# A change to a kernel

A Trainium2 kernel in raw Bass. Each change is traced through the code before it is run; then its result is given, and at the end why.

## The inputs

From the reference program:

~~~python
D_MODEL = 1024
BATCH = 1
SEQ = 256
DEPTH = 2
GRID_W = 64
N_MIXERS = 4
GROUP_WIDTH = D_MODEL // N_MIXERS
HEAD_DIM = 64
Q_BLOCK = 128
EPS = 1e-6
NA_HEADS = GROUP_WIDTH // HEAD_DIM
NA_WIN_ROWS = 8
NA_WIN_COLS = 16
DIFF_HEADS = GROUP_WIDTH // HEAD_DIM
DIFF_QK_DIM = HEAD_DIM // 2
DIFF_V_DIM = HEAD_DIM
GQA_HEADS = GROUP_WIDTH // HEAD_DIM
GQA_KV_HEADS = GQA_HEADS // 2
ROPE_THETA = 10000.0
MLA_HEADS = GROUP_WIDTH // HEAD_DIM
MLA_Q_LORA = GROUP_WIDTH
MLA_KV_LORA = GROUP_WIDTH // 2
MLA_NOPE_DIM = HEAD_DIM
MLA_ROPE_DIM = HEAD_DIM // 2
MLA_V_DIM = HEAD_DIM
D_FF = -(-8 * D_MODEL // (3 * 256)) * 256
IN_SIZES = (
    NA_HEADS * HEAD_DIM, NA_HEADS * HEAD_DIM, NA_HEADS * HEAD_DIM,
    DIFF_HEADS * 2 * DIFF_QK_DIM, DIFF_HEADS * 2 * DIFF_QK_DIM, DIFF_HEADS * DIFF_V_DIM,
    GQA_HEADS * HEAD_DIM, GQA_KV_HEADS * HEAD_DIM, GQA_KV_HEADS * HEAD_DIM,
    MLA_Q_LORA, MLA_KV_LORA, MLA_ROPE_DIM,
)
IN_WIDTH = sum(IN_SIZES)
DEPTH_2 = 4
def setup_inputs(seed=0):
    out = dict(first_inputs(seed))
    for name, value in second_inputs(seed + 1).items():
        if name != "x":
            out[name + "_2"] = value
    return out
def setup_inputs(seed=0):
    import zlib
    import numpy as np
    out = dict(_drawn_inputs(seed))
    spreads = {}
    factors = {'diff_lambda_q2': 3.659,
     'gqa_q_norm': 7.432,
     'gqa_k_norm': 7.125,
     'mla_q_norm': 6.372,
     'mla_kv_norm': 3.713,
     'ada_b_2': 2.767,
     'norm_gain_2': 3.075,
     'swa_sinks_2': 8.0,
     'gla_b_gate_2': 8.0,
     'gla_head_norm_2': 8.0}
    for name, (base, spread) in spreads.items():
        noise = np.random.default_rng([zlib.crc32(name.encode()), seed]).standard_normal(out[name].shape)
        drawn = base * np.exp(spread * noise) if base else spread * noise
        out[name] = __import__('jax').numpy.asarray(drawn.astype(out[name].dtype))
    for name, factor in factors.items():
        out[name] = (out[name] * factor).astype(out[name].dtype)
    return out
~~~

## The kernel

This version passes the check below. Parts that the changes do not touch are left out, as marked.

~~~python
import math
from contextlib import ExitStack
import numpy as np
import concourse.bass as bass
from concourse import mybir
P = 128
D = 1024
SEQ = 256
NT = SEQ // P
KT = D // P
HD = 64
DFF = 2816
# ... lines 13 to 36 left out
class Plan:
# ... lines 38 to 56 left out
        return self.unit_end.get(h, (None, None))
    def score(self, h):
        return self.begin.get(h)
    def transpose(self, h):
        return self.begin.get(h - 2)
# ... lines 62 to 68 stand in the diff
SWA = Plan([4] * 6, [2] * 8 + [1] * 15 + [2, 2, 1, 2, 2], range(6, 22), [11, 13, 15, 17, 20, 21, 23, 25],
           "00 01 10 02 03 11 12 13", [2, 4, 6, 8, 13, 17, 20, 24], 16)
GLA = Plan([4] * 13, [3, 4, 1] + [1] * 60, [], [45, 46, 49, 50, 52, 53, 55, 57], "00 10 01 11 02 12 03 13")
GLA_LEVEL = {16: 0, 18: 1, 22: 2, 26: 3, 30: 4, 34: 5, 38: 6}
GLA_STATE = {39: 1, 40: 2, 41: 3}
# ... lines 74 to 88 left out
def build(nc, wts, ada, ada_b, x_in, c_row, rel_bias, col1, row1, gain_mix, gain_ffn, col2, row2,
# ... lines 90 to 93 left out
    with ctx:
        def sb(name, shape, dt=f32):
            return ctx.enter_context(nc.sbuf_tensor(name, shape, dt))
        def sem(name):
            return ctx.enter_context(nc.semaphore(name))
# ... lines 99 to 103 left out
        cvec = sb("cvec", [P, D])
# ... lines 105 to 108 left out
        x = sb("x", [P, NT, D])
        rows = sb("rows", [P, NT, D])
        gain = sb("gain", [P, D])
# ... lines 112 to 148 left out
        psu = ctx.enter_context(nc.psum_tensor("psu", [P, 2, 512], f32))
        pso = ctx.enter_context(nc.psum_tensor("pso", [P, 512], f32))
        psm = ctx.enter_context(nc.psum_tensor("psm", [P, 512], f32))
        psy = ctx.enter_context(nc.psum_tensor("psy", [P, 4, 512], f32))
        ps8 = psy[:].rearrange("p b (c n) -> p (b c) n", c=2)
        psy2 = psy[:].rearrange("p (t b) n -> p t (b n)", t=NT)
        dfq, dfk, dfv, naq = (w(512 * i, 512) for i in range(4))
        mcq, gqr, gqT, mv = (w(512 * i, 512) for i in range(4, 8))
# ... lines 157 to 162 left out
        scratch = rows[:].rearrange("p t n -> p (t n)")
# ... lines 164 to 189 left out
        bank_free = sem("bank_free")
# ... lines 191 to 216 left out
        o_evac = sem("o_evac")
# ... lines 218 to 221 left out
        gq_tr = sem("gq_tr")
        gq_lam = sem("gq_lam")
        gqa_ready = sem("gqa_ready")
# ... lines 225 to 322 left out
        def _(sp):
# ... lines 324 to 353 left out
            for t in range(NT):
                sp.wait_ge(out_ready, t + 1)
                sp.dma_start(out[:, t], rows[:, t]).then_inc(stored, 16)
# ... lines 357 to 367 left out
        def _(pool):
# ... lines 369 to 372 left out
            for l in range(DEPTH1):
# ... lines 374 to 377 left out
                if l == 0:
                    pool.wait_ge(h_ready, 8)
                    pool.dma_start(cvec[:], c_row[0].partition_broadcast(P)).then_inc(c_loaded, 16)
                    pool.wait_ge(bank_free, 2)
# ... lines 382 to 397 left out
            pool.wait_ge(o_evac, item0[0] + 16)
# ... lines 399 to 403 left out
            for g4 in range(4):
                pool.dma_start(ada_raw[:, g4 // 2, g4 % 2 * D:(g4 % 2 + 1) * D],
                               fox_rows[g4 * D:(g4 + 1) * D].partition_broadcast(P)).then_inc(fox_row[g4], 16)
# ... lines 407 to 423 left out
            pool.dma_start(nab[:, 0:D], final_gain[0].partition_broadcast(P)).then_inc(gain_loaded, 16)
        mm = nc.tensor.matmul
        def pe_unit_cols(pe, c, bank, n=2):
# ... lines 427 to 491 left out
        def pe_in_quarter(pe, l, c, j, part, b0, kind, q):
# ... lines 493 to 495 left out
            if part == 0:
                pe.wait_ge(lo_done, unit_no(l, c) + 1)
                pe.wait_ge(bank_free, b0 + j - 1)
# ... lines 499 to 506 left out
        def pe_turn(pe, g, m, bank=1):
# ... lines 508 to 512 left out
        def pe_slab_quarter(pe, l, c, s, part, g, first_t=0):
# ... lines 514 to 524 left out
            for ff, half in chunks:
                cols = slice(ff * 1024 + half * 512, ff * 1024 + half * 512 + 512)
                for j, (h, b) in enumerate(((ahi, whi[:, k]), (alo, whi[:, k]), (ahi, wlo[:, k]))):
                    last = mm(psy[:, 2 * t + half, :], h[:, (2 * s + ff) % 4, toks], b[:, cols],
# ... lines 529 to 534 left out
        def act_turn(act, l, c, m, g, bank=1):
# ... lines 536 to 538 left out
            nc.scalar.copy(ahi[:, m % 4], psu[:, bank, 0:SEQ]).then_inc(m_hi, 1)
        def dve_turn(dve, m, g, bank=1):
            dve.wait_ge(m_hi, 8 * g + m + 1)
            nc.vector.tensor_tensor(alo[:, m % 4], psu[:, bank, 0:SEQ], ahi[:, m % 4].bitcast(f32), ALU.subtract).then_inc(m_lo, 1)
        def pe_norm(pe, m, q):
            def turned(kt, t):
                return mm(ps8[:, kt, t * P:(t + 1) * P], x[:, t, kt * P:(kt + 1) * P], rows[:, t, 0:P],
# ... lines 546 to 554 left out
        def pe_ffn(pe, l, c0, n, bo, par):
            def gu(c, i, f, bank):
                pe.wait_ge(lo_done, unit_no(l, c, i) + 1)
                pe.wait_ge(bank_free, bo + f - 1)
                pe_unit_cols(pe, c, bank).then_inc(unit_mm, 1)
            def dn(c, i, s, aslot, last_step=False):
# ... lines 561 to 565 left out
                for t, half, ff in chunks:
                    toks = slice(t * P, t * P + P)
                    cols = slice(ff * 1024 + half * 512, ff * 1024 + half * 512 + 512)
                    for j, (h, b) in enumerate(((ahi, whi[:, k]), (alo, whi[:, k]), (ahi, wlo[:, k]))):
                        last = mm(psy[:, 2 * t + half, :], h[:, aslot + ff, toks], b[:, cols],
# ... lines 571 to 575 left out
            pe.wait_ge(bank_free, bo)
            pe_lead_cols(pe, l, c0, (par, 1 - par), 2 * n + 1)
            for b in range(4):
                mm(fold(psy[:, b, :], 4, P), zeros[:], zeros[:].unsqueeze(1).to_broadcast([P, 4, P]),
# ... lines 580 to 587 left out
        def score_at(plan, k):
            return psy[:, 2] if plan.joint[k] and k % 2 == 1 else psu[:, 0]
# ... lines 590 to 594 left out
        def pe_begin(pe, I0, items, plan, h, first):
# ... lines 596 to 606 left out
            if k is not None and (k % 2 == 0 or not plan.joint[k]):
                heads = items[k:k + 2] if plan.joint[k] else items[k:k + 1]
                if k >= 1:
                    pe.wait_ge(max_ready if items[k - 1]["table"] is not None else p_ready, I0 + k)
                for it in heads:
                    if it["pre"] is not None:
                        pe.wait_ge(*it["pre"])
# ... lines 614 to 621 left out
        def pe_value(pe, I0, items, plan, h):
            k = plan.value(h)
            if k is not None:
                it = items[k]
                pe.wait_ge(pt_ready, I0 + k + 1)
                if k >= 1:
                    pe.wait_ge(o_evac, I0 + k)
                if it["vpre"] is not None:
                    pe.wait_ge(*it["vpre"])
                for t, kc, at in blocks(it):
                    last = mm(psm[:, t * HD:(t + 1) * HD], probT[:, k % 2, at:at + P],
                              it["v"][kc], start=(kc == 0), stop=(kc == 1 or at == P))
                last.then_inc(o_done, 1)
        def pe_mix_turn(pe, I0, plan, h, g):
            m = plan.turn.get(h)
            if m is not None:
                pe.wait_ge(o_evac, I0 + 2 * m + 2)
                pe_turn(pe, g, m)
# ... lines 640 to 649 stand in the diff
            if k is not None:
                act.wait_ge(t_done, I0 + k + 1)
                if k >= 2:
                    act.wait_ge(o_done, I0 + k - 1)
                lo = spans(items[k])[0].start
                nc.scalar.copy(probT[:, k % 2, lo:], pso[:, lo:]).then_inc(pt_ready, 1)
        def act_exp(act, I0, items, plan, h):
            k = plan.score(h)
            if k is not None:
                it = items[k]
                act.wait_ge(max_ready, I0 + k + 1)
                plain = it["table"] is None
# ... lines 662 to 666 left out
                for t, span in enumerate(spans(it)):
                    last = nc.scalar.activation(prob[:, k % 2, span], src[:, span], ACT.Exp, bias=nmax[:, k % 4, t:t + 1],
                                                scale=1.0 if plain else -1.0,
                                                accum_out=psum_[:, k % 4, t:t + 1])
                last.then_inc(p_ready, 1)
        def dve_divide(dve, I0, it, k):
# ... lines 673 to 678 left out
            if it["pair"] == 1:
                nc.vector.tensor_scalar(rsum[:, k % 4], rsum[:, k % 4], lamt[:, 4:5], None, ALU.mult)
                nc.vector.drain()
            o = rows[:, :, it["col"]:it["col"] + HD]
            dst = fold(h32[:, 0, 0:P], NT, HD) if it["pair"] == 1 else o
            last = nc.vector.tensor_tensor(dst, fold(psm[:, 0:P], NT, HD), rsum[:, k % 4].unsqueeze(2).to_broadcast([P, NT, HD]),
                                           ALU.mult)
            if it["pair"] == 1:
                nc.vector.drain()
                last = nc.vector.tensor_tensor(o, o, dst, ALU.subtract)
            last.then_inc(o_evac, 1)
        def dve_negated(dve, I0, it, k, src):
            dve.wait_ge(s_done, I0 + k + 1)
            if it["table"] is None:
# ... lines 693 to 697 left out
            for t, span in enumerate(spans(it)):
                last = nc.vector.tensor_tensor_reduce(prob[:, k % 2, span], src[:, span], it["table"](t), -it["slope"],
# ... lines 700 to 735 left out
        def act_mean(t, half, src, junk, sums, to):
            first = nc.scalar.activation(junk, src, ACT.Square, accum_out=sums)
            nc.scalar.drain()
            if half == 0:
                nc.scalar.activation(mean[:, t:t + 1], sums, ACT.Identity, bias=epsc[:], scale=1.0 / D)
                return first, None
            return first, nc.scalar.activation(to, sums, ACT.Sqrt, bias=mean[:, t:t + 1], scale=1.0 / D)
        CHUNKS = ((0,), (1,), (2, 3), (4, 5), (6, 7))
        def act_sums(act, m):
            for t in range(NT):
                if t == 0 and m <= 2 * DEPTH1:
# ... lines 747 to 750 left out
                    nc.scalar.activation(rows[:, t], x[:, t], ACT.Square, accum_out=ss[:, 2 * t:2 * t + 1])
                    nc.scalar.drain()
                    nc.scalar.activation(sd[:, t:t + 1], ss[:, 2 * t:2 * t + 1], ACT.Sqrt, bias=epsc[:], scale=1.0 / D).then_inc(std_ready, 1)
                    continue
                for half in range(2):
# ... lines 756 to 760 left out
                    _, last = act_mean(t, half, x[:, t, cols], rows[:, t, cols], ss[:, 2 * t + half:2 * t + half + 1], sd[:, t:t + 1])
                last.then_inc(std_ready, 1)
        def act_norm(act, q, scale, bias, between=None):
            for ks in CHUNKS:
                act.wait_ge(tr_done, 8 * q + ks[-1] // 2 * 2 + 2)
                for k in ks:
                    nc.scalar.activation(hw[:, k], ps8[:, k], ACT.Identity, scale=scale[:, k:k + 1],
# ... lines 768 to 792 left out
        def dve_scale(dve, m, t):
# ... lines 794 to 796 left out
            nc.vector.tensor_scalar(rows[:, t, 0:P], ident[:], rs[:, t:t + 1], None, ALU.mult).then_inc(xn_ready, 1)
# ... lines 798 to 807 left out
        def act_post(act, m, l, c):
            for t in range(NT):
                for half in range(2):
                    b = 2 * t + half
                    wait_y(act, m, b, l, c)
                    first, last = act_mean(t, half, psy[:, b], w(3072, 512), ss[:, b:b + 1], sd[:, 2 + t:3 + t])
                    first.then_inc(ysq_ready, 1)
                last.then_inc(ystd_ready, 1)
        def dve_post(dve, m, l, c):
            dve_lo(dve, l, c, quarters=(0, 2))
            dve.wait_ge(gain_loaded, 16 * (m + 1))
            def gained(b):
                cols = slice(b % 2 * 512, b % 2 * 512 + 512)
                dve.wait_ge(ysq_ready, 4 * m + b + 1)
                nc.vector.tensor_tensor(rows[:, b // 2, cols], psy[:, b], gain[:, cols], ALU.mult)
            def update(t):
# ... lines 824 to 826 left out
                for half in range(2):
                    cols = slice(half * 512, half * 512 + 512)
                    nc.vector.scalar_tensor_tensor(out=x[:, t, cols], in0=rows[:, t, cols], scalar=rs[:, 2 + t:3 + t],
# ... lines 830 to 836 left out
        def act_ffn(act, l, c0, n, par):
            def silu(c, i, f, bank):
# ... lines 839 to 841 left out
                nc.scalar.activation(sg[:, bank], psu[:, bank, 0:SEQ], ACT.Silu).then_inc(silu_done, 1)
            act_table(ACT.Silu)
            for f, bank in ((0, par), (1, 1 - par)):
                act.wait_ge(unit_mm, unit_no(l, c0 + f) + 1)
                nc.scalar.activation(sg[:, bank], psu[:, bank, 0:SEQ], ACT.Silu).then_inc(silu_done, 1)
# ... lines 847 to 856 left out
        def dve_ada(dve, a, s, half):
            dve.wait_ge(ada_loaded[half], 16 * (a * STEPS + s + 1))
            for j in range(2):
                tile = ada_raw[:, half, j * D:(j + 1) * D]
# ... lines 861 to 871 left out
        def dve_ffn(dve, l, c0, n, par, a):
            def activations(f, bank, aslot):
                dve.wait_ge(silu_done, n * NF + f + 1)
                nc.vector.tensor_tensor(a32[:, bank], sg[:, bank], psu[:, bank, SEQ:2 * SEQ], ALU.mult).then_inc(bank_free, 1)
# ... lines 876 to 895 left out
        def pe_gate(pe, n, which):
            if which == 0:
                pe.wait_ge(ada_done, STEPS * (n + 1))
            for j in range(KT):
                o = (pso if j < 4 else psm)[:, (j % 4) * P:(j % 4 + 1) * P]
                col = 16 + 24 * which + j
                last = mm(o, mod[:, n, col:col + 1].to_broadcast([P, P]), ident[:], start=True, stop=True)
            last.then_inc(gate_mm, 1)
        def act_gate(act, n, which):
            act.wait_ge(gate_mm, 2 * n + which + 1)
            act.wait_ge(x_ready, 4 + 4 * (2 * (DEPTH1 + n) + which))
            nc.scalar.copy(gain[:, 0:512], pso[:])
            nc.scalar.copy(gain[:, 512:1024], psm[:]).then_inc(gate_bcast, 1)
        def dve_gated(dve, n, which, c):
            dve.wait_ge(gate_bcast, 2 * n + which + 1)
            for t in range(NT):
                for half in range(2):
                    cols = slice(half * 512, half * 512 + 512)
                    wait_y(dve, 2 * (DEPTH1 + n) + which, 2 * t + half, DEPTH1, c)
                    nc.vector.tensor_tensor(rows[:, t, cols], psy[:, 2 * t + half], gain[:, cols], ALU.mult)
                    nc.vector.drain()
                    nc.vector.tensor_tensor(x[:, t, cols], x[:, t, cols], rows[:, t, cols], ALU.add).then_inc(x_ready, 1)
        def dve_columns(dve, n, which):
            nc.vector.scalar_tensor_tensor(out=acol[:, 8 * which:8 * which + 8], in0=mod[:, n, 8 + 24 * which:16 + 24 * which],
                                           scalar=1.0, in1=pcol2[:, 16 * n + 8 * which:16 * n + 8 * which + 8],
                                           op0=ALU.add, op1=ALU.mult).then_inc(acol_ready, 1)
        def item(q, k, v, col, sink=None, nsink=None, pair=None, causal=False, pre=None, vpre=None, table=None, tpre=None, slope=1.0):
            return dict(q=q, k=k, v=v, col=col, sink=sink, nsink=nsink, pair=pair, causal=causal, pre=pre, vpre=vpre,
                        table=table, tpre=tpre, slope=slope)
        def na_table(h):
            return lambda t: fold(nab[:], NT, 4, SEQ)[:, t, h]
        def distance_table(t):
# ... lines 928 to 932 left out
            return lambda t: nab[:, h * P:(h + 1) * P] if t == 0 else ada_raw[:, h // 8, h % 8 * SEQ:(h % 8 + 1) * SEQ]
        def heads1(l):
            out, b0 = [], l * 32
            for c in range(2):
                for kv in range(2):
# ... lines 938 to 951 stand in the diff
                out.append(item(naq[ps, c:c + SEQ], nak[ps, c:c + SEQ],
                                [nav[:, kc * 256 + h * HD:kc * 256 + (h + 1) * HD] for kc in range(2)],
                                512 + h * HD, table=na_table(h), tpre=(na_ready, l + 1),
                                pre=(bank_free, b0 + 9), vpre=(bank_free, b0 + 10)))
            for h in range(4):
# ... lines 957 to 963 stand in the diff
                if t == 0:
                    pe.wait_ge(ml_h, 3 * l + 3)
                    pe.wait_ge(lo_done, unit_no(l, C1_SMALL) + 1)
                ks, toks = part_of(C1_SMALL), slice(t * P, t * P + P)
                for o, kts, base, width in (((psy[:, 2, 0:384] if t == 0 else psu[:, 1, 0:384]), (0, 1), 0, 384),
                                            ((psy[:, 3, :] if t == 0 else psm[:]), (2,), 768, 512)):
# ... lines 970 to 976 left out
            def quarter(j, part):
# ... lines 978 to 980 left out
                if j >= 11:
                    if j == 11 and part in (0, 2):
                        pe.wait_ge(bank_free, b0 + 10)
# ... lines 984 to 989 left out
                if u == 9:
                    pe_lead_quarter(pe, l, j, j, part, "rows", 2 * l, 160)
                else:
                    pe_in_quarter(pe, l, j, at, part, b0, "cols" if u in COLS1 else "rows", 2 * l)
            for h in range(MIX.slots):
# ... lines 995 to 999 left out
                if h == 5:
                    pe.wait_ge(ml_norm, l + 1)
                    for t in range(NT):
                        for k in range(2):
                            nc.tensor.transpose(psy[:, 2, k * SEQ + t * P:k * SEQ + (t + 1) * P],
                                                mcq[:, t * 256 + k * P:t * 256 + (k + 1) * P], ident[:])
                        last = nc.tensor.transpose(psy[:, 3, t * P:(t + 1) * P], mckv[:, t * 160:t * 160 + P], ident[:])
                    last.then_inc(ml_tr, 1)
                if h == 11:
                    pe.wait_ge(gq_rope, l + 1)
# ... lines 1010 to 1016 stand in the diff
                if h in (17, 18, 19, 20):
                    if h == 17:
                        pe.wait_ge(ml_rope, l + 1)
                        pe.wait_ge(gqa_ready, l + 1)
# ... lines 1021 to 1023 left out
                    for hd in (h0, h0 + 1):
                        for t in range(NT):
                            last = nc.tensor.transpose(psy[0:96, 3, hd % 2 * SEQ + t * P:hd % 2 * SEQ + (t + 1) * P],
# ... lines 1027 to 1029 left out
        def act_mix1(act, l):
            I0, items = l * 20, heads1(l)
            dst = {0: (naq, HD ** -0.5), 1: (nak, 1.0), 2: (nav, 1.0), 4: (dfk, 1.0), 5: (dfv, 1.0), 6: (gqr, 1.0), 8: (mcq, 1.0)}
            def evac(j):
                act.wait_ge(unit_mm, unit_no(l, j) + 1)
                if j == C1_SMALL:
                    for t in range(NT):
                        q, kv = (psy[:, 2, 0:384], psy[:, 3]) if t == 0 else (psu[:, 1, 0:384], psm[:])
                        nc.scalar.activation(qf[:, t * 384:(t + 1) * 384], q, ACT.Copy, scale=96 ** -0.5)
                        nc.scalar.copy(fold(kcat, NT, 4, 96)[:, t, :, 0:HD], fold(kv, 4, P)[:, :, 0:HD])
                        last = nc.scalar.copy(fold(mv, NT, 4, HD)[:, t], fold(kv, 4, P)[:, :, HD:P])
                    last.then_inc(ml_evac, 1)
                    return
                u, src = W_IN1[j], psy[:, (j - (j > C1_SMALL)) % 2]
                if u == 3:
                    for c in range(2):
                        last = nc.scalar.activation(dfq[:, c * SEQ:(c + 1) * SEQ], src[:, c * SEQ:(c + 1) * SEQ], ACT.Identity,
                                                    scale=dscale[:, c:c + 1], bias=zcol[:])
                    last.then_inc(bank_free, 1)
                elif u == 7:
                    nc.scalar.copy(fold(gkr, NT, P), fold(src, NT, 256)[:, :, 0:P])
                    nc.scalar.copy(fold(gv, NT, P), fold(src, NT, 256)[:, :, P:256]).then_inc(bank_free, 1)
                elif u == 9:
                    nc.scalar.copy(mckv, src[:, 0:320]).then_inc(bank_free, 1)
                else:
                    nc.scalar.activation(dst[u][0], src, ACT.Copy, scale=dst[u][1]).then_inc(bank_free, 1)
            for h in range(MIX.slots):
# ... lines 1057 to 1063 left out
                if h == 2:
# ... lines 1065 to 1070 left out
                    nc.scalar.activation(sd[:, 0:2], ss[:, 0:2], ACT.Sqrt, bias=epsc[:], scale=1.0 / 256)
                    nc.scalar.activation(sd[:, 2:4], ss[:, 2:4], ACT.Sqrt, bias=epsc[:], scale=1.0 / 128).then_inc(ml_std, 1)
                if h == 5:
                    act.wait_ge(ml_tr, l + 1)
                    for k in range(3):
                        if k == 2:
                            act.wait_ge(ml_h, 3 * l + 1)
                        src = psy[:, 2 + k // 2, k % 2 * SEQ:(k % 2 + 1) * SEQ]
                        nc.scalar.activation(h32[:, k % 2], src, ACT.Identity, scale=pcol[:, l, 16 + k:17 + k], bias=zcol[:])
                        nc.scalar.drain()
                        nc.scalar.copy(ahi[:, k], h32[:, k % 2]).then_inc(ml_hi, 1)
                if h == 7:
                    act.wait_ge(gq_sum, l + 1)
                    nc.scalar.activation(gs[:, 1, 0:12], gs[:, 0, 0:12], ACT.Sqrt, bias=epsc[:], scale=1.0 / HD).then_inc(gq_std, 1)
                    nc.scalar.activation(lamt[:, 2:4], lamt[:, 0:2], ACT.Exp).then_inc(gq_lam, 1)
                if h == 8 and l == 0:
                    act.wait_ge(c_loaded, 16)
                    nc.scalar.activation(cvec[:], cvec[:], ACT.Silu).then_inc(c_ready, 1)
# ... lines 1089 to 1101 stand in the diff
                if h in MIX.turn:
                    act_turn(act, l, C1_O, MIX.turn[h], l)
                if h == 33:
                    act_table(ACT.Sqrt)
                if j is not None and j < 14:
                    act_hi(act, l, j + SPLIT)
        def dve_mix1(dve, l):
# ... lines 1109 to 1119 left out
            def head_sums():
                dve.wait_ge(bank_free, l * 32 + 4)
# ... lines 1122 to 1128 left out
                nc.vector.tensor_reduce(out=gs[:, 0, 0:8], in_=fold(qs, 8, HD), op=ALU.add, axis=AX.X)
                nc.vector.tensor_reduce(out=gs[:, 0, 8:12], in_=fold(ks, 4, HD), op=ALU.add, axis=AX.X)
                nc.vector.tensor_reduce(out=lamt[:, 0:2], in_=fold(scratch[:, 1536:1600], 2, 32), op=ALU.add,
                                        axis=AX.X).then_inc(gq_sum, 1)
            def head_norm():
# ... lines 1134 to 1136 left out
                for src, n, at in ((gqr, 8, 0), (gkr, 4, 8)):
                    v = fold(src, n, HD)
                    nc.vector.tensor_tensor(v, v, gs[:, 2, at:at + n].unsqueeze(2).to_broadcast([P, n, HD]), ALU.mult)
                nc.vector.drain()
                for src, n, gn in ((gqr, 8, "gq"), (gkr, 4, "gk")):
                    v = fold(src, n, HD)
                    nc.vector.tensor_tensor(v, v, prow[:, ROW1[gn][0]:ROW1[gn][1]].unsqueeze(1).to_broadcast([P, n, HD]), ALU.mult)
# ... lines 1144 to 1153 left out
            def latent_rope():
# ... lines 1155 to 1167 left out
                    a, b = slice(16 * i, 16 * i + 16), slice(16 - 16 * i, 32 - 16 * i)
                    nc.vector.tensor_tensor(kv_[:, :, a], kr[:, :, b], ms[:, :, a], ALU.mult)
                nc.vector.drain()
                nc.vector.tensor_tensor(qr, u, v, ALU.add)
                nc.vector.tensor_tensor(kr, ku, kv_, ALU.add)
# ... lines 1173 to 1179 stand in the diff
                nc.vector.drain()
                nc.vector.tensor_tensor(fold(sq, NT, 256), dh, dh, ALU.mult)
                nc.vector.tensor_scalar(gain64, prow[:, 0:64], prow[:, 321:322], None, ALU.mult)
                nc.vector.drain()
                nc.vector.tensor_reduce(out=gs[:, 0, 0:8], in_=fold(sq, 8, HD), op=ALU.add, axis=AX.X).then_inc(sub_sum, 1)
            def sub_norm():
# ... lines 1186 to 1188 left out
                nc.vector.tensor_tensor(dh4, dh4, fold(gs[:, 2, 0:8], NT, 4).unsqueeze(3).to_broadcast([P, NT, 4, HD]), ALU.mult)
                nc.vector.drain()
                nc.vector.tensor_tensor(dh4, dh4, gain64.unsqueeze(1).unsqueeze(1).to_broadcast([P, NT, 4, HD]),
                                        ALU.mult).then_inc(mix_ready, 1)
            for h in range(MIX.slots):
# ... lines 1194 to 1200 left out
                if h == 7:
                    head_sums()
                if h == 8:
                    head_norm()
                if h == 9:
# ... lines 1206 to 1214 stand in the diff
                if h in (16, 20):
                    if h == 16:
                        dve.wait_ge(pool_loads, 16 * 3)
                        dve.wait_ge(c_ready, 1)
                    dve_ada(dve, l, 0, (h - 16) // 4)
# ... lines 1220 to 1222 left out
        def heads_swa(n):
            out = []
            sidx = n // 3
            for ch in range(8):
                for half in range(2):
# ... lines 1228 to 1231 left out
                    out.append(item(s_qT[ps, ch * SEQ:(ch + 1) * SEQ],
                                    s_kT[ps, (ch // 4) * SEQ:(ch // 4 + 1) * SEQ],
                                    [s_vv[:, kc * 256 + kvh * HD:kc * 256 + (kvh + 1) * HD] for kc in range(2)],
                                    len(out) * HD, table=window_table, sink=prow2[:, at:at + 1], nsink=nsink[:, at:at + 1],
                                    causal=True, pre=(swa_evac, 5 * sidx + 2 + ch // 2)))
            return out
        f_qT, f_kT, f_v = w(0, 2048), w(2048, 2048), w(4096, 2048)
        def heads_fox(b0):
            out = []
            for h in range(16):
                ps, c = slice(64 * (h % 2), 64 * (h % 2) + 64), (h // 2) * SEQ
                out.append(item(f_qT[ps, c:c + SEQ], f_kT[ps, c:c + SEQ],
                                [f_v[:, kc * D + h * HD:kc * D + (h + 1) * HD] for kc in range(2)], h * HD,
                                table=forget_table(h), tpre=(fox_tab, h // 4 + 1), causal=True,
                                pre=(bank_free, b0 + 3 + 3 * (h // 4)), vpre=(bank_free, b0 + 4 + 3 * (h // 4))))
# ... lines 1247 to 1252 left out
        def g_bank(t, h):
            return psu[:, h // 2] if t == 0 else (pso, psm)[h // 2]
# ... lines 1255 to 1267 left out
        def pe_swa(pe, n, c0, b0):
            s5, I0, g = 5 * (n // 3), item0[n], DEPTH1 + n
            items = heads_swa(n)
            def heads(r):
# ... lines 1272 to 1274 left out
                for c in range(2):
                    for t in range(NT):
                        last = nc.tensor.transpose(psy[:, 3, c * SEQ + t * P:c * SEQ + (t + 1) * P],
                                                   s_roped[:, r % 2, t * 256 + c * P:t * 256 + (c + 1) * P], ident[:])
                last.then_inc(swa_tr, 1)
            for h in range(SWA.slots):
                for i, (j, part) in enumerate(SWA.quarters[h]):
                    if j < 6:
                        pe_in_quarter(pe, DEPTH1, c0 + j, j, part, b0, "rows", 2 * g)
                    else:
                        if j == 6 and part in (0, 2):
                            pe.wait_ge(bank_free, b0 + 6)
# ... lines 1287 to 1296 left out
        def pe_fox(pe, n, c0, b0):
            I0, g = item0[n], DEPTH1 + n
            items = heads_fox(b0)
            for h in range(FOX.slots):
                for i, (j, part) in enumerate(FOX.quarters[h]):
                    if j == 0:
                        pe_lead_quarter(pe, DEPTH1, c0, 0, part, "cols", 2 * g, 16)
                    elif j < 13:
                        pe_in_quarter(pe, DEPTH1, c0 + j, j, part, b0, "cols" if j % 3 != 0 else "rows", 2 * g)
                    else:
                        if j == 13 and part in (0, 2):
                            pe.wait_ge(fox_ce, 1)
                            pe.wait_ge(bank_free, b0 + (12 if part == 0 else 13))
# ... lines 1310 to 1316 left out
                if h == 4:
                    pe.wait_ge(fox_c, 1)
                    for t in range(NT):
                        last = nc.tensor.transpose(psy[:, 2, t * 16:(t + 1) * 16], f_c[:, t * P:(t + 1) * P], ident[0:16, 0:16])
                    last.then_inc(fox_tr, 1)
        def pe_gla(pe, n, c0, b0):
# ... lines 1323 to 1326 left out
            for h in range(GLA.slots):
                for j, part in GLA.quarters[h]:
                    if j == 0:
                        pe_lead_quarter(pe, DEPTH1, c0, 0, part, "cols", 2 * g, 16)
                    elif j < 13:
                        pe_in_quarter(pe, DEPTH1, c0 + j, j, part, b0, "cols" if j < 5 else "rows", 2 * g)
                    else:
                        if j == 13 and part == 2:
                            pe.wait_ge(bank_free, b0 + 13)
                        pe_slab_quarter(pe, DEPTH1, c0 + 13, j - 13, part, g, 1 if j == 13 else 0)
                if h == 4:
                    pe.wait_ge(bank_free, b0 + 1)
# ... lines 1339 to 1352 left out
                if h in GLA_LEVEL:
                    lv = GLA_LEVEL[h]
                    if lv == 0:
                        pe.wait_ge(bank_free, b0 + 5)
# ... lines 1357 to 1372 left out
                if h in (32, 33, 36):
                    c = {32: 0, 33: 1, 36: 2}[h]
                    if c == 0:
                        pe.wait_ge(g_kr, 1)
                        pe.wait_ge(bank_free, b0 + 9)
# ... lines 1378 to 1408 left out
        def act_swa(act, n, c0, b0):
# ... lines 1410 to 1412 left out
            def evac(j):
                act.wait_ge(unit_mm, unit_no(DEPTH1, c0 + j) + 1)
                src = psy[:, j % 2]
                if j == 2:
                    nc.scalar.copy(s_vv, src).then_inc(bank_free, 1)
                else:
# ... lines 1419 to 1421 left out
                    nc.scalar.activation(s_raw[:, r % 2], src, ACT.Copy, scale=1.0 if r == 0 else HD ** -0.5).then_inc(bank_free, 1)
            for h in range(SWA.slots):
# ... lines 1424 to 1430 left out
                if h in SWA_HEADS:
                    r = SWA_HEADS[h]
                    act.wait_ge(swa_tr, s5 + r + 1)
                    nc.scalar.copy(s_kT if r == 0 else s_qT[:, (r - 1) * 512:r * 512], psy[:, 3]).then_inc(swa_evac, 1)
# ... lines 1435 to 1440 left out
        def act_fox(act, n, c0, b0):
            I0, g = item0[n], DEPTH1 + n
            items = heads_fox(b0)
            for h in range(FOX.slots):
# ... lines 1445 to 1447 left out
                if j is not None and 1 <= j < 13:
                    act.wait_ge(unit_mm, unit_no(DEPTH1, c0 + j) + 1)
                    grp, which = (j - 1) // 3, (j - 1) % 3
                    src = psy[:, j % 2]
                    if which == 0:
                        nc.scalar.activation(f_qT[:, grp * 512:(grp + 1) * 512], src, ACT.Copy, scale=HD ** -0.5).then_inc(bank_free, 1)
                    elif which == 1:
                        nc.scalar.copy(f_kT[:, grp * 512:(grp + 1) * 512], src).then_inc(bank_free, 1)
                    else:
                        dst = fold(f_v, NT, D)[:, :, grp * 256:(grp + 1) * 256]
                        nc.scalar.copy(dst, fold(src, NT, 256)).then_inc(bank_free, 1)
# ... lines 1459 to 1462 left out
                if h == 0:
                    act.wait_ge(bank_free, b0 + 1)
# ... lines 1465 to 1470 left out
                if h == 4:
                    act.wait_ge(fox_tr, 1)
                    nc.scalar.copy(lcq, psy[:, 2, 0:32]).then_inc(fox_ce, 1)
                if j is not None and j < 16:
                    act_hi(act, DEPTH1, c0 + j + SPLIT)
        def act_gla(act, n, c0, b0):
            g = DEPTH1 + n
            def evac(j):
# ... lines 1479 to 1494 left out
                last.then_inc(bank_free, 1)
# ... lines 1496 to 1498 left out
            for h in range(GLA.slots):
# ... lines 1500 to 1525 left out
                if h == 21:
                    act.wait_ge(g_kt, 1)
                    nc.scalar.copy(fold(g_krow, 2, 512), psu[:]).then_inc(g_kr, 1)
                if h == 40:
                    act.wait_ge(bank_free, b0 + 11)
# ... lines 1531 to 1534 left out
                if h in (43, 44):
# ... lines 1536 to 1543 left out
                    nc.scalar.activation(gs[:, 1, 4 * hp:4 * hp + 4], gs[:, 0, 4 * hp:4 * hp + 4], ACT.Sqrt, bias=epsc[:],
                                         scale=1.0 / 256).then_inc(g_std, 1)
# ... lines 1546 to 1551 left out
        def dve_swa(dve, n, c0, b0):
# ... lines 1553 to 1555 left out
            for h in range(SWA.slots):
                dve_steps(dve, I0, items, SWA, h, g)
                if h in SWA_ROPE:
                    r = SWA_ROPE[h]
                    nc.vector.drain()
                    dve.wait_ge(bank_free, b0 + (r + 1 if r < 2 else r + 2))
# ... lines 1562 to 1569 left out
        def dve_fox(dve, n, c0, b0):
            I0, g = item0[n], DEPTH1 + n
            items = heads_fox(b0)
            for h in range(FOX.slots):
                dve_steps(dve, I0, items, FOX, h, g)
                if h == 0:
                    dve.wait_ge(unit_mm, unit_no(DEPTH1, c0) + 1)
                    nc.vector.tensor_scalar(f_x, psy[0:16, 0, 0:SEQ], pcol2[0:16, 16 * DEPTH2:16 * DEPTH2 + 1], None,
                                            ALU.add).then_inc(bank_free, 1)
# ... lines 1579 to 1589 left out
        def dve_gla(dve, n, c0, b0):
# ... lines 1591 to 1632 left out
            for h in range(GLA.slots):
# ... lines 1634 to 1651 left out
                if h == 16:
                    dve.wait_ge(g_dex, 1)
                    dve.wait_ge(bank_free, b0 + 5)
# ... lines 1655 to 1684 left out
                if h == 43:
                    dve.wait_ge(bank_free, b0 + 12)
# ... lines 1687 to 1692 left out
                if h == 47:
                    roots(1)
                    head_rows(2)
                    dve.wait_ge(bank_free, b0 + 13)
# ... lines 1697 to 1759 left out
        def _(dve):
# ... lines 1761 to 1784 left out
            for n in range(DEPTH2):
# ... lines 1786 to 1795 left out
                for which, end, ahead in ((0, c0 + nin + 3, c0 + nin + 5), (1, c0 + nin + 4 + FFN_UNITS - 1, c0 + nin + 4 + FFN_UNITS + 1)):
                    m = 2 * g + which + 1
                    dve_gated(dve, n, which, end)
                    if m == 2 * (DEPTH1 + DEPTH2):
                        break
                    dve_columns(dve, n + which, 1 - which)
# ... lines 1802 to 1805 left out
                    if which == 0:
# ... lines 1807 to 1811 left out
            for t in range(NT):
# ... lines 1813 to 1815 left out
                nc.vector.scalar_tensor_tensor(out=rows[:, t], in0=x[:, t], scalar=rs[:, t:t + 1], in1=nab[:, 0:D],
                                               op0=ALU.mult, op1=ALU.mult).then_inc(out_ready, 1)
def _unit(a):
    k, n = a.shape[0] // P, a.shape[1]
    u = np.zeros((P, UNIT), np.float32)
    u[:, :k * n] = a.reshape(k, P, n).transpose(1, 0, 2).reshape(P, k * n)
    return u
def _cols(v):
    return v.reshape(-1, P).T
# ... lines 1825 to 1835 left out
def _slabs(w_o):
    return [_unit(w_o[s * 256:(s + 1) * 256]) for s in range(4)]
def _weights(a):
    units = []
    for l in range(DEPTH1):
        win = a["w_in"][l]
        q = win[:, 1536:1792].reshape(D, 4, HD)[:, [0, 2, 1, 3]].reshape(D, 256)
        win = np.concatenate([win[:, :1536], q, win[:, 1792:]], 1)
        columns = _column_units(win)
        small = np.zeros((P, UNIT), np.float32)
# ... lines 1846 to 1853 stand in the diff
        i = seen[kind]
        seen[kind] += 1
        win, w_o = a[f"{kind}_w_in_2"][i], a[f"{kind}_w_o_2"][i]
        if kind == "swa":
            order = [(2 * (c // 4) + half) * 4 + c % 4 for c in range(8) for half in range(2)]
            q = win[:, :D].reshape(D, 16, HD)[:, order].reshape(D, D)
            units += _column_units(np.concatenate([win[:, D:D + 256], q[:, 0:256], win[:, D + 256:], q[:, 256:]], 1))
            w_o = w_o.reshape(16, HD, D)[order].reshape(D, D)
# ... lines 1862 to 1864 left out
        else:
            columns = _column_units(win)
            units += [columns[12]] + [columns[4 * which + grp] for grp in range(4) for which in range(3)]
        units += _slabs(w_o) + _ffn_units(a["ffn_w_gu_2"][n], a["ffn_w_down_2"][n])
    return np.stack(units)
def _constants():
    tok = np.arange(SEQ)
    def by_tile(t):
        return t.reshape(NT, P, -1).transpose(1, 0, 2).reshape(P, -1).astype(np.float32)
    def pair(t):
# ... lines 1875 to 1888 left out
    sc, ss_ = (np.tile(v, (1, 4)) for v in turn(tok, HD, 150000.0))
# ... lines 1890 to 1898 left out
    c2 = np.concatenate([by_tile(sc), by_tile(ss_), pair(causal), pair(window), same & (s <= t),
# ... lines 1900 to 1902 left out
def layout(a):
    c1, c2 = _constants()
    ada = a["ada_w_2"].reshape(4, D, 24, 2, P).transpose(0, 2, 4, 3, 1).reshape(96, P, UNIT)
# ... lines 1906 to 1911 left out
    col2 = np.concatenate([_cols(a["norm_gain_2"][n, i]) for n in range(DEPTH2) for i in range(2)]
                          + [np.pad(a["fox_b_f_2"].reshape(16, 1), ((0, P - 16), (0, 0)))], 1)
    row2 = np.concatenate([a["swa_sinks_2"].reshape(-1), a["gla_head_norm_2"].reshape(-1)])
    x = a["x"][0].reshape(NT, P, D).transpose(1, 0, 2)
    return {
        "wts": _weights(a), "ada": ada, "ada_b": _cols(a["ada_b_2"]).reshape(P, 4, 48), "x_in": x, "c_row": a["c_2"],
        "rel_bias": a["na_rel_bias"], "col1": col1, "row1": row1, "gain_mix": a["post_mix_norm"],
        "gain_ffn": a["post_ffn_norm"], "col2": col2, "row2": row2, "gate_w": a["gla_w_gate_up_2"][0],
        "gate_b": a["gla_b_gate_2"], "final_gain": a["final_norm_2"].reshape(1, D), "ident_in": np.eye(P, dtype=np.float32),
        "cst1": c1, "cst2": c2,
    }
def kernel(**inputs):
# ... lines 1924 to 1928 left out
    out = nc.dram_tensor("out", (P, NT, D), mybir.dt.float32, kind="ExternalOutput").ap()
    build(nc, **args, out=out)
    r = run_bass_kernel_spmd(nc, [arrays], core_ids=[0])
    return r.results[0]["out"].transpose(1, 0, 2).reshape(1, SEQ, D)
~~~

## The check

Each version is built for the chip and then run in the instruction-level simulator with its race detector on. The run must end, and the outputs must be finite and agree with the reference within bounds. A version can fail by a data race, a semaphore race, a deadlock, NaN or inf, wrong values, a read of memory that it has not written, or a refusal by the build. The simulator fills memory that was never written with NaN and refuses most reads of bytes that still belong to an earlier tile.

## Change 1, to the kernel above

~~~diff
--- before.py
+++ after.py
@@ -62,7 +62,7 @@
     def value(self, h):
         return self.begin.get(h - 3)
 MIX = Plan([2 if u is None else 4 for u in W_IN1], [3, 3, 2] + [2] * 11 + [1] * 20 + [2] * 4, range(12, 32),
-           [17, 19, 28, 29, 30, 31, 33, 35], "00 01 10 02 03 11 12 13",
+           [24, 25, 28, 29, 30, 31, 33, 35], "00 01 10 02 03 11 12 13",
            [2, 3, 5, 7, 10, 11, 13, 14, 18, 22, 26, 30, 34], 24)
 FOX = Plan([4] * 13, [3, 4, 1] + [2] * 30, [9, 10, 11, 12, 13, 14, 15, 16, 17, 18, 19, 20, 23, 24, 25, 26],
            [14, 16, 18, 20, 26, 27, 28, 30], "00 01 10 11 02 12 03 13", None, 23)
@@ -640,10 +640,10 @@
         def pe_mix1_turn(pe, l, I0, h):
             m = MIX.turn.get(h)
             if m is not None:
-                if m in (2, 3):
+                if m < 2:
                     pe.wait_ge(mix_ready, l + 1)
                 else:
-                    pe.wait_ge(o_evac, I0 + (2 * m + 2 if m < 2 else 2 * m + 6))
+                    pe.wait_ge(o_evac, I0 + 2 * m + 6)
                 pe_turn(pe, l, m)
         def act_copy(act, I0, items, plan, h):
             k = plan.transpose(h)
@@ -938,14 +938,14 @@
                     ps = slice(64 * kv, 64 * kv + 64)
                     out.append(item(gqT[ps, c * SEQ:(c + 1) * SEQ], gkT[ps, :],
                                     [gv[:, kc * P + kv * HD:kc * P + (kv + 1) * HD] for kc in range(2)],
-                                    (2 * c + kv) * HD, pre=(gqa_ready, l + 1), vpre=(bank_free, b0 + 4)))
+                                    256 + (2 * c + kv) * HD, pre=(gqa_ready, l + 1), vpre=(bank_free, b0 + 4)))
             for h in range(4):
                 for which in range(2):
                     p0, c = 64 * (h % 2) + 32 * which, (h // 2) * SEQ
                     ps = slice(p0, p0 + 32)
                     out.append(item(dfq[ps, c:c + SEQ], dfk[ps, c:c + SEQ],
                                     [dfv[:, kc * 256 + h * HD:kc * 256 + (h + 1) * HD] for kc in range(2)],
-                                    256 + h * HD, table=distance_table, slope=2.0 ** (-8.0 * (h + 1) / 4), pair=which,
+                                    h * HD, table=distance_table, slope=2.0 ** (-8.0 * (h + 1) / 4), pair=which,
                                     pre=(bank_free, b0 + 6), vpre=(bank_free, b0 + 7)))
             for h in range(4):
                 ps, c = slice(64 * (h % 2), 64 * (h % 2) + 64), (h // 2) * SEQ
@@ -957,7 +957,7 @@
                 out.append(item(qcT[0:96, h * SEQ:(h + 1) * SEQ], kcT[0:96, h * SEQ:(h + 1) * SEQ],
                                 [mv[:, kc * 256 + h * HD:kc * 256 + (h + 1) * HD] for kc in range(2)],
                                 768 + h * HD, pre=(ml_cev, 4 * l + 4), vpre=(ml_evac, l + 1)))
-            return out
+            return out[4:12] + out[0:4] + out[12:]
         def pe_mix1(pe, l):
             I0, b0, items = l * 20, l * 32, heads1(l)
             def small(t):
@@ -1010,7 +1010,7 @@
                     pe.wait_ge(ml_evac, l + 1)
                     for t in range(NT):
                         for k in range(2):
-                            nc.tensor.transpose(psy[:, 2, k * SEQ + t * P:k * SEQ + (t + 1) * P],
+                            nc.tensor.transpose(psu[:, 1, k * SEQ + t * P:k * SEQ + (t + 1) * P],
                                                 gqr[:, t * 256 + k * P:t * 256 + (k + 1) * P], ident[:])
                         last = nc.tensor.transpose(psy[:, 3, t * P:(t + 1) * P], gkr[:, t * P:(t + 1) * P], ident[:])
                     last.then_inc(gq_tr, 1)
@@ -1089,13 +1089,13 @@
                     act_table(ACT.Exp)
                 if h == 11:
                     act.wait_ge(gq_tr, l + 1)
-                    nc.scalar.activation(gqT, psy[:, 2], ACT.Copy, scale=HD ** -0.5)
+                    nc.scalar.activation(gqT, psu[:, 1], ACT.Copy, scale=HD ** -0.5)
                     nc.scalar.copy(gkT, psy[:, 3, 0:SEQ]).then_inc(gqa_ready, 1)
                 if h in (17, 18, 19, 20):
                     act.wait_ge(ml_ctr, 4 * l + h - 16)
                     to, h0 = qcT if h < 19 else kcT, (h - 17) % 2 * 2
                     nc.scalar.copy(to[0:96, h0 * SEQ:(h0 + 2) * SEQ], psy[0:96, 3]).then_inc(ml_cev, 1)
-                if h == 27:
+                if h == 22:
                     act.wait_ge(sub_sum, l + 1)
                     nc.scalar.activation(gs[:, 1, 0:8], gs[:, 0, 0:8], ACT.Sqrt, bias=epsc[:], scale=1.0 / HD).then_inc(sub_std, 1)
                     act_table(ACT.Exp)
@@ -1173,7 +1173,7 @@
                 nc.vector.drain()
                 nc.vector.tensor_copy(fold(kcat, NT, 4, 96)[:, :, :, 64:96],
                                       kr.unsqueeze(2).to_broadcast([P, NT, 4, 32])).then_inc(ml_rope, 1)
-            dh = rows[:, :, 256:512]
+            dh = rows[:, :, 0:256]
             dh4 = dh.rearrange("p t (h d) -> p t h d", h=4)
             sq, gain64 = qf[:, 0:512], qf[:, 512:512 + HD]
             def sub_sums():
@@ -1206,9 +1206,9 @@
                     head_rope()
                 if h == 15:
                     latent_rope()
-                if h == 26:
+                if h == 22:
                     sub_sums()
-                if h == 27:
+                if h == 23:
                     sub_norm()
                 if h in MIX.lo:
                     dve_lo(dve, l, MIX.lo[h] + SPLIT)
@@ -1846,8 +1846,8 @@
         small[:, :768] = a["mla_w_uq"][l].reshape(2, P, 384).transpose(1, 0, 2).reshape(P, 768)
         small[:, 768:1280] = a["mla_w_ukv"][l]
         units += [small if u is None else columns[u] for u in W_IN1]
-        w_o = a["w_o"][l].reshape(4, 256, D)[[2, 1, 0, 3]]
-        w_o[0] = w_o[0].reshape(4, HD, D)[[0, 2, 1, 3]].reshape(256, D)
+        w_o = a["w_o"][l].reshape(4, 256, D)[[1, 2, 0, 3]]
+        w_o[1] = w_o[1].reshape(4, HD, D)[[0, 2, 1, 3]].reshape(256, D)
         units += _slabs(w_o.reshape(D, D)) + _ffn_units(a["ffn_w_gate_up"][l], a["ffn_w_down"][l])
     seen = {"swa": 0, "gla": 0, "fox": 0}
     for n, kind in enumerate(KINDS2):
~~~

### Trace

1. Hunks in diff order:
 - `MIX` turns 0 and 1 move from slots 17, 19 to 24, 25 (PSUM `psu[:,1]`, `ahi`/`alo` slots 0, 1).
 - `pe_mix1_turn`: `mix_ready` now gates m<2, and every other turn waits `o_evac` at I0+2m+6.
 - `heads1`: grouped-query outputs go to `rows` columns 256..511, differential outputs to 0..255.
 - The return order becomes differential 0..7, grouped-query 8..11, then 12..19 unchanged.
 - Slot 11: the `gqr` transposes and their ACT read move from `psy[:,2]` to `psu[:,1]`.
 - The ACT sub-norm square root moves from slot 27 to 22.
 - `dh` becomes `rows[:,:,0:256]`.
 - DVE `sub_sums` goes 26→22 and `sub_norm` 27→23.
 - Host `w_o` block order becomes [1,2,0,3], with the head permutation on block 1.

2. Do host rows match device columns? Original blocks are 0 neighbourhood, 1 differential, 2 grouped-query, 3 latent. Device columns hold differential 0..255, grouped-query 256..511, neighbourhood 512.., latent 768... [1,2,0,3] matches. Grouped-query position 2c+kv holds head 2kv+c, giving 0,2,1,3, which is the permutation now on `w_o[1]`. Values line up.

3. Does each turn wait for its columns? Turn m covers columns 128m..128m+127. Turns 0, 1 are differential after sub-norm: `mix_ready`. Turn 2 waits I0+10, covering items 8, 9. Turn 3 waits I0+12, covering items 10, 11. Turn 4 waits I0+14 (items 12, 13), and turn 7 waits I0+20. All correct.

4. Are the differential operands ready at slot 12? `pre=(bank_free, b0 + 6)`. Quarters issued by slot: 3, 6, 8, then two each for slots 3..13, so slot 11 ends at 26. Six ordinary units plus the two-quarter small unit make 26. The small unit lies before this point, since PE waits `ml_evac` at slot 11. So the sixth unit ends at slot 11 and its ACT evacuation precedes the slot-12 exponential. FOX has the same margin: item 8 starts at 17 needing `b0 + 9`, whose 36 quarters end at slot 16. The value wait `b0 + 7` needs 30 quarters, ending at slot 13, against value slot 15. No cycle appears. `W_IN1` itself is left out.

5. Can item 1's score in `psy[:,2]` overwrite something live at slot 12? If items 0 and 1 are joint, `score_at` sends item 1 to `psy[:,2]`, and item 0 no longer waits `gqa_ready`. The old transposes there would have been exposed, but they now use `psu[:,1]`. Earlier contents, the latent transposes and the small product, are covered by `pe.wait_ge(ml_evac, l + 1)` at slot 11. That closes it.

6. Is `psu[:,1]` free at slot 11 and until turn 0? Its previous tenant is `small(1)`, read by ACT before `ml_evac`, which PE waits on ahead of the transposes. The output is 512 fp32 columns, one bank. Its ACT read precedes `gqa_ready`; PE waits for that at slot 17, and turn 0 writes the bank at 24. `psy[:,3]` still has the same slot-17 wait before its next transposes. Closed.

7. Do the score waits follow the new item types? PE waits `max_ready` if the preceding item has a table, otherwise `p_ready`. k=2: `max_ready` I0+2, DVE has read both scores. k=8: item 7 has a table, `max_ready` I0+8. k=10: item 9 is plain, `p_ready` I0+10. k=12: item 11 is plain, `p_ready` I0+12, so ACT has finished reading `psy[:,2]` before slab work writes it. The choice is computed from the reordered list.

8. Are all eight differential outputs written before `sub_sums`? Item 7 begins at 19 and its value slot is 22. Formerly item 11 began at 23 and sums ran at 26: the same distance of three. The divisions are on DVE, `dve_steps` comes earlier, and `nc.vector.drain()` opens `sub_sums`. Grouped-query item 8 writes columns 256.. and does not touch `dh`.

9. Can ACT at slot 22, waiting `sub_sum`, lock the pipeline? DVE needs item 7's `o_done`. PE's value 7 needs `pt_ready` I0+8, from ACT's copy at slot 21, and `o_evac` I0+7, from DVE slot 21. PE's begin 10 needs exponential 9, ACT slot 21. The ACT slot-22 exponential stands before this block: the lines after it are only turn and conversion work. PE's quarter at 22 opens unit 10, whose low half is entry 7 of `MIX.lo`, slot 14, with SPLIT 3 (13 entries serving up to unit 15). `sub_norm` at 23 follows ACT 22, and turn 0 at 24 follows it. No cycle.

10. Does `sq` in `qf[:,0:512]` or `gain64` overwrite query data too early? PE transposes the latent queries and keys at slots 17..20. DVE at 22 has already waited for PE's value of item 7, issued at slot 22. The Trainium skill states that TensorE matmuls start and complete in program order, so that increment covers the transposes. `latent_rope` on DVE ended at slot 15.

11. Do slabs see their turns? Quarters reach 42 at slot 25, so slab 0 starts at 26 and runs through 29. Turns 0, 1 at 24, 25 feed it. Turn 4 reuses `ahi[:,0]` at slot 30, after slab 0, as turns 2..7 keep their slots. Closed.

12. Does scratch in `rows` clash? The slot-15 division formerly wrote columns 0..63 and still does. Through slot 20 the new writes stay within 0..191, narrower than before. The second-map temporary `h32[:,0,0:P]` is now written at about slot 16; its readers belong to the slot-5 latent conversion, long finished, with PE having passed `small`.

13. Is `lamt[:,4:5]` ready at slot 16 for item 1? ACT supplies the exponentials at slot 7 under `gq_lam`. The DVE line forming column 4 is left out; the printed helpers run at 7, 8 and the rope slots up to 15. Likewise `gqT`, `gkT` and `gv` must now live until about slot 26, and the overlays in lines 157 to 162 are left out. Printed slices give `gqT` its own 512 columns beside `mcq`, `gqr` and `mv`; no printed line overwrites it in that time.

14. The riskiest new access is the early score in `psy[:,2]`, closed by the slot-11 `ml_evac` wait together with the move to `psu[:,1]`. Next is the longer life of `gqT`/`gkT`, against which nothing printed speaks. The slot shifts are consistent and values match the host order. The forecast is that the version passes.

Verdict before the run: it passes the check (chance of passing: 80 in 100).

### Result

The version passed the check. It also gave the right result on a Trainium2 chip.

## Why change 1 passed

A near version failed with a data race:

~~~text
PsumBankConflict: PSUM bank conflict (core 0): PE WRITE(psy) and the earlier Activation READ(psy) both use PSUM bank 6, partitions 0-31, and nothing orders them: the earlier instruction is Activation instruction #61 and engine PE is only synchronized with Activation instructions through #60.
Prior Instruction I-9358 : ACT Activation wait:S[gq_tr]>=1 out=[dt.float32@work_set+3072:[[10560, 128], [1, 512]]] in=[dt.float32@psy_set+1024:[[2048, 128], [1, 512]], 0, 0.125, 0] func=ActivationFunctionType.Copy 
[cut]
~~~

From that version to this one:

~~~diff
--- before.py
+++ after.py
@@ -1011,5 +1011,5 @@
                     for t in range(NT):
                         for k in range(2):
-                            nc.tensor.transpose(psy[:, 2, k * SEQ + t * P:k * SEQ + (t + 1) * P],
+                            nc.tensor.transpose(psu[:, 1, k * SEQ + t * P:k * SEQ + (t + 1) * P],
                                                 gqr[:, t * 256 + k * P:t * 256 + (k + 1) * P], ident[:])
                         last = nc.tensor.transpose(psy[:, 3, t * P:(t + 1) * P], gkr[:, t * P:(t + 1) * P], ident[:])
@@ -1090,5 +1090,5 @@
                 if h == 11:
                     act.wait_ge(gq_tr, l + 1)
-                    nc.scalar.activation(gqT, psy[:, 2], ACT.Copy, scale=HD ** -0.5)
+                    nc.scalar.activation(gqT, psu[:, 1], ACT.Copy, scale=HD ** -0.5)
                     nc.scalar.copy(gkT, psy[:, 3, 0:SEQ]).then_inc(gqa_ready, 1)
                 if h in (17, 18, 19, 20):
~~~

The reorder puts the differential items first. Their scores read `dfq` and `dfk`, and the first of them wait only for `pre=(bank_free, b0 + 6)`. With grouped-query items in front, every first score waited for `gqa_ready`, which ACT raises after both slot-11 copies. That wait left the front of the queue with the reorder. `score_at` sends an odd joint item to `psy[:, 2]`, so a PE write can reach that bank while ACT still copies the transposed queries.

The near version shows this. Its message names a PE write of `psy` and the earlier `Activation READ(psy)` on bank 6, the read having `wait:S[gq_tr]>=1` and scale 0.125, which is `HD ** -0.5` in the `gqT` copy. PE was synchronized with ACT only through #60 and the read is #61. The PE instruction is cut; item 1's score is likely.

Here transposes and copy both use `psu[:, 1]`. Its former reader, the small unit's evacuation, is closed by `pe.wait_ge(ml_evac, l + 1)` before the transposes. PE next writes it at turn 0, slot 24, after `pe.wait_ge(gqa_ready, l + 1)` at slot 17. `psy[:, 3]` has that wait before its next transposes. The deciding rule is the message's and the PSUM page's: two engines on one bank and quadrant must be ordered.

The trace in hindsight. The forecast was right. Step 5 decided it: it saw that item 0 no longer waits `gqa_ready` and that the old transposes in `psy[:,2]` would have been exposed; step 6 closed the new bank.

The count in step 9, "13 entries serving up to unit 15", holds: entries 0 to 12 of `MIX.lo` with SPLIT 3 serve units 3 to 15. Steps 4, 9, 12 and 13 leaned on left-out lines: `W_IN1`, the order inside DVE slots, the `lamt[:,4:5]` line and the work-set overlays. The pass settles the doubts of step 13 about `lamt` and the longer life of `gqT` and `gkT` for this input.

To carry over. When reordering work items, list the waits that the old first item carried for everyone, and check each PSUM bank those waits also guarded against the new first items' writes.
